# A change to a kernel

A Trainium2 kernel in Tile for eight cores. Each change is traced through the code before it is run; then its result is given, and at the end why.

## The inputs

From the reference program:

~~~python
D_MODEL = 1024
BATCH = 1
SEQ = 1024
DEPTH = 2
GRID_W = 64
CTX_LEN = 256
HEAD_DIM = 64
NA_HEADS = 6
NA_DIM = NA_HEADS * HEAD_DIM
NA_ROWS = 8
NA_COLS = 16
NA_QBLOCK = 16
NA_KSPAN = 32
HG_HEADS = 6
HG_DK = 64
HG_DV = 64
HG_DIM = HG_HEADS * HG_DV
HG_CHUNK = 64
CONV_DIM = 256
CONV_WIDTH = 3
MIX_DIM = NA_DIM + HG_DIM + CONV_DIM
N_EXPERTS = 16
EXPERT_DIM = 512
EC_CAPACITY_FACTOR = 2
ROPE_BASE = 10000.0
NORM_EPS = 1e-6
N_MOD = 6
kernel_name = 'hybrid_na_hgrn2_shortconv_ecmoe_dit'
_drawn_inputs = setup_float32
def setup_float32(seed: int = 0) -> dict:
    key = jax.random.key(0)
    ks = jax.random.split(key, 20)
    nrm = jax.random.normal
    d = D_MODEL
    in_cols = sum(_in_sizes())
    return {
        'x': nrm(ks[0], (BATCH, SEQ, d), jnp.float32),
        'c': nrm(ks[1], (BATCH, d), jnp.float32),
        'ctx': nrm(ks[2], (BATCH, CTX_LEN, d), jnp.float32),
        'c_ctx': nrm(ks[3], (d,), jnp.float32),
        'w_mod': nrm(ks[4], (DEPTH, d, N_MOD * d), jnp.float32) * (0.5 * d ** -0.5),
        'b_mod': 0.02 * nrm(ks[5], (DEPTH, N_MOD * d), jnp.float32),
        'norm1_w': 1.0 + 0.1 * nrm(ks[6], (DEPTH, d), jnp.float32),
        'w_in': nrm(ks[7], (DEPTH, d, in_cols), jnp.float32) * d ** -0.5,
        'na_q_norm': 1.0 + 0.1 * nrm(ks[8], (DEPTH, HEAD_DIM), jnp.float32),
        'na_k_norm': 1.0 + 0.1 * nrm(ks[9], (DEPTH, HEAD_DIM), jnp.float32),
        'na_rpb': 0.5 * nrm(ks[10], (DEPTH, NA_HEADS, 2 * NA_ROWS - 1, 2 * NA_COLS - 1), jnp.float32),
        'hg_lb_logits': nrm(ks[11], (2, DEPTH, HG_HEADS * HG_DK), jnp.float32),
        'hg_norm': 1.0 + 0.1 * nrm(ks[12], (DEPTH, HG_DV), jnp.float32),
        'conv_w': nrm(ks[13], (DEPTH, CONV_WIDTH, CONV_DIM), jnp.float32) * CONV_WIDTH ** -0.5,
        'w_out': nrm(ks[14], (DEPTH, MIX_DIM, d), jnp.float32) * MIX_DIM ** -0.5,
        'norm2_w': 1.0 + 0.1 * nrm(ks[15], (DEPTH, d), jnp.float32),
        'w_router': nrm(ks[16], (DEPTH, d, N_EXPERTS), jnp.float32) * d ** -0.5,
        'w_exp_gate': nrm(ks[17], (DEPTH, N_EXPERTS, d, EXPERT_DIM), jnp.float32) * d ** -0.5,
        'w_exp_up': nrm(ks[18], (DEPTH, N_EXPERTS, d, EXPERT_DIM), jnp.float32) * d ** -0.5,
        'w_exp_down': nrm(ks[19], (DEPTH, N_EXPERTS, EXPERT_DIM, d), jnp.float32) * EXPERT_DIM ** -0.5,
    }
def setup_float32(seed=0):
    import zlib
    import numpy as np
    out = dict(_drawn_inputs(seed))
    spreads = {}
    factors = {'ctx': 2.939, 'na_q_norm': 8.0, 'na_k_norm': 8.0, 'na_rpb': 6.267, 'hg_norm': 3.305}
    for name, (base, spread) in spreads.items():
        noise = np.random.default_rng([zlib.crc32(name.encode()), seed]).standard_normal(out[name].shape)
        drawn = base * np.exp(spread * noise) if base else spread * noise
        out[name] = jnp.asarray(drawn.astype(out[name].dtype))
    for name, factor in factors.items():
        out[name] = (out[name] * factor).astype(out[name].dtype)
    return out
def setup_inputs():
    return {k: jnp.asarray(v).astype(jnp.bfloat16) for k, v in setup_float32(0).items()}
~~~

## The kernel

This version passes the check below. Parts that the changes do not touch are left out, as marked.

~~~python
import numpy as np
import ml_dtypes
import concourse.bass as bass
from concourse import mybir
from concourse.libnrt import PhysicalAddress
from concourse.replica_groups import get_dma_mask_from_physical, logical_to_physical_core_id
BF = mybir.dt.bfloat16
F32 = mybir.dt.float32
AF = mybir.ActivationFunctionType
ALU = mybir.AluOpType
AX = mybir.AxisListType
G8 = [list(range(8))]
T, C, TC = 128, 32, 160
RB = 4
# ... lines 15 to 28 left out
def _tables():
# ... lines 30 to 32 left out
    for m in range(128):
        hb, i = divmod(m, 64)
        blk, j = divmod(i, 16)
        src = hb * 64 + (blk ^ 1) * 16 + j
# ... lines 37 to 40 left out
    same = (s[:, None] // 32) == (s[None, :] // 32)
# ... lines 42 to 54 left out
    for c in range(8):
# ... lines 56 to 72 left out
        for q in range(128):
            r, col = 2 * c + q // 64, q % 64
# ... lines 75 to 82 left out
def kernel(tc, ins, outs):
    nc = tc.nc
    V, S, Gp, PE = nc.vector, nc.scalar, nc.gpsimd, nc.tensor
    tabs = {k: nc.inline_tensor(v, name="tab_" + k) for k, v in _tables().items()}
    pid = nc.partition_id()
    kb = (0xFE40 >> (pid * 2)) % 4
    def exch(items):
        with tc.collective(replica_groups=G8, shared_outs=[it[0] for it in items], sems=len(items)) as cc:
            incs = []
            for sem, (o, i, kind, pat) in zip(cc.sems, items):
                incs.append(cc.remote_dma_broadcast_einops(o, i, remote_sem=sem, **{kind: pat}))
# ... lines 94 to 97 left out
    with es:
        cp = es.enter_context(tc.sbuf_pool(name="cp", bufs=1))
        wp = es.enter_context(tc.sbuf_pool(name="wp", bufs=1))
        xp = es.enter_context(tc.sbuf_pool(name="xp", bufs=1))
        ps = es.enter_context(tc.psum_pool(name="ps", bufs=1))
        def b1(shape=(128, 512), dt=F32):
            return ps.tile(list(shape), dt, name="b1", tag="b1", bufs=4)
        def b2(shape=(128, 1024), dt=F32):
            return ps.tile(list(shape), dt, name="b2", tag="b2", bufs=2)
        def pe_warm(n, src=None):
            pw = b1()[:] if src is None else b2()[:, 0:512]
            src = cbf if src is None else src
            for _ in range(n):
                PE.matmul(pw, lhsT=src[:, 0:128], rhs=src[:, 0:512], start=True, stop=True, skip_group_check=True)
# ... lines 112 to 118 left out
        wrb = cp.tile([128, 2, 8, 16], BF, name="wrb")
# ... lines 120 to 127 left out
        cb2 = cp.tile([128, 256], BF, name="cb2")
# ... lines 129 to 135 left out
        nhalf = cp.tile([128, 1], F32, name="nhalf")
# ... lines 137 to 143 left out
        zp = cp.tile([128, 2, 164], BF, name="zp")
# ... lines 145 to 153 left out
        iota, thr, flip = cb2[:, 0:128], cb2[:, 128:256], cbf[:, 512:640]
# ... lines 155 to 158 left out
        rp = nc.dram_tensor("rp", [2, 26, 6, 128], BF)
        mcd, mcs = [], []
        def sigmoid_(out, in_):
            S.activation(out, in_, AF.Tanh, scale=0.5)
            V.tensor_scalar(out, out, 0.5, 0.5, ALU.mult, ALU.add)
        def rstd_(out, in_, scale):
            V.tensor_scalar(out, in_, scale, 1e-6, ALU.mult, ALU.add)
            return Gp.tensor_tensor(out, out, nhalf[0:out.shape[0]].to_broadcast(list(out.shape)), ALU.pow)
        def load_mc(l, eng):
            mc = cp.tile([128, 2, 6, 8], F32, name="mc", tag="mc", bufs=2)
            for v in range(2):
                eng.dma_start(out=mc[:, v], in_=modd[l][v].rearrange("(s p k) -> p s k", s=6, k=8))
            mcs.append(mc)
        def ring(src, gate=None):
            w = wp.tile([128, 8, 384], BF, name="win", tag="win", bufs=RB)
            n = src.shape[2]
            if gate is not None:
                Gp.tensor_copy(w[0:1, 0, 0:1], gate)
            nc.sync.dma_start(out=w[:, :, 0:n], in_=src)
            return w
        def load_wm(l):
            v_ = ins["w_mod"][l].rearrange("(p k) n -> p k n", k=8)
            return [ring(v_[:, :, 384 * hf:384 * hf + 384]) for hf in range(2)]
        WORD = [1, 4, 5, 0, 2, 6, 3, 8, 9, 7]
        def load_win(l, gate=None, i0=0, i1=10, out=None):
# ... lines 184 to 190 stand in the diff
            return [(ring(v_[:, :, n0:n1]), n0, n1) for n0, n1 in ((0, 384), (384, 768), (768, 1024))]
        def adaln(l, wms, bm, mm):
            nc.scalar.dma_start(out=bm, in_=ins["b_mod"][l:l + 1, :].to_broadcast([2, 768]))
            pm = b2()
            for hf in range(2):
                for k in range(8):
                    PE.matmul(pm[0:2, 512 * hf:512 * hf + 384], lhsT=csil[:, :, k], rhs=wms[hf][:, k], start=(k == 0), stop=(k == 7), skip_group_check=True)
            V.tensor_tensor(mm.rearrange("p (h f) -> p h f", h=2), pm[0:2].rearrange("p (h f) -> p h f", h=2)[:, :, 0:384], bm.rearrange("p (h f) -> p h f", h=2), ALU.add)
            exch([(modd[l][:].rearrange("a (r n) -> a r n", r=8), mm, "repeat", "R a n -> S a R n")])
# ... lines 200 to 210 left out
        with ExitStack() as stk:
# ... lines 212 to 214 left out
            nc.sync.dma_start(out=cvec[:, 0], in_=ins["c"][0].rearrange("(p k) -> p k", k=8))
            nc.sync.dma_start(out=cvec[:, 1], in_=ins["c_ctx"][:].rearrange("(p k) -> p k", k=8))
            v_ = ins["w_mod"][0].rearrange("(p k) n -> p k n", k=8)
            wm0 = [ring(v_[:, :, 0:384])]
            nc.sync.dma_start(out=xb, in_=ins["x"][0])
            nc.sync.dma_start(out=xcb, in_=ins["ctx"][0])
            wm0.append(ring(v_[:, :, 384:768]))
            wins = {0: load_win(0, None, 0, 1)}
            nc.scalar.dma_start(out=bm0, in_=ins["b_mod"][0:1, :].to_broadcast([2, 768]))
            nc.scalar.dma_start(out=cf[:], in_=tabs["cf"][:])
            for n, nm in enumerate(("norm1_w", "norm2_w")):
                nc.scalar.dma_start(out=nw[:, :, n], in_=ins[nm][:].rearrange("l (p k) -> p l k", k=8))
            V.memset(warm[:], 0.0)
            V.memset(nhalf[:], -0.5)
# ... lines 229 to 231 left out
            S.activation(warm[:], warm[:], AF.Tanh)
            sigmoid_(csg[:], cvec[:])
            V.tensor_tensor(csil[:], csg[:], cvec[:], ALU.mult)
            for l in range(2):
                nc.scalar.dma_start(out=zt[6 * l:6 * l + 6].rearrange("h (r q) -> h r q", r=26)[:, 2:17, 48:79], in_=ins["na_rpb"][l])
            for n, nm in enumerate(("na_q_norm", "na_k_norm")):
                for hf in range(2):
                    nc.scalar.dma_start(out=qkw[64 * hf:64 * hf + 64, :, n], in_=ins[nm][:].rearrange("l d -> d l"))
            for z in (vbd, khat):
                Gp.memset(z[:], 0.0)
            for v in range(2):
                Gp.memset(aw3[v][:], 0.0)
            Gp.memset(rst[:], 1.0)
            Gp.memset(rst[:, 0::160], 0.0)
            Gp.memset(rst[:, 128::160], 0.0)
            Gp.memset(rst16[:], 1.0)
            Gp.memset(rst16[:, 0::16], 0.0)
# ... lines 249 to 260 left out
            V.tensor_tensor(mm0.rearrange("p (h f) -> p h f", h=2), pm[0:2].rearrange("p (h f) -> p h f", h=2)[:, :, 0:384], bm0.rearrange("p (h f) -> p h f", h=2), ALU.add)
            (sem,) = cc0.sems
            mo_ = modd[0][:].rearrange("a (r n) -> a r n", r=8)
            cc0.wait_inc(sem, cc0.remote_dma_broadcast_einops(mo_, mm0, remote_sem=sem, repeat="R a n -> S a R n"), acquire=[mo_])
            load_mc(0, nc.sync)
            load_win(0, None, 1, 2, wins[0])
            nc.sync.dma_start(out=cbf[:], in_=tabs["cbf"][:])
            nc.sync.dma_start(out=pcs[:], in_=tabs["pc"][bass.ds(pid, 1)].rearrange("a p f -> (a p) f"))
            load_win(0, None, 2, RB, wins[0])
            for z in (qbd, zp, zed):
                V.memset(z[:], 0.0)
            nc.scalar.dma_start(out=hgw2[:], in_=ins["hg_norm"][:].rearrange("l v -> (l v)").unsqueeze(0).to_broadcast([128, 128]))
            for l in range(2):
                for j in range(3):
                    nc.scalar.dma_start(out=cw_[:, l, j], in_=ins["conv_w"][l, j].rearrange("(b p) -> p b", p=128))
            for l in range(2):
                nc.scalar.dma_start(out=rp[l].rearrange("r h q -> h r q"), in_=zt[6 * l:6 * l + 6].rearrange("h (r q) -> h r q", r=26))
            for d_ in range(2):
                nc.gpsimd.dma_start(out=lg[:, d_], in_=ins["hg_lb_logits"][d_].rearrange("l (b p) -> p l b", p=128))
# ... lines 280 to 288 left out
        for l in range(2):
# ... lines 290 to 293 left out
            def router_w():
                V.tensor_copy(wrf[:], wrb[:, l])
                for v in range(1 if last else 2):
                    V.tensor_tensor(wrs[:, v], wrb[:, l], aco[:, 1, v].unsqueeze(2).to_broadcast([128, 8, 16]), ALU.mult)
            ts_ = cp.tile([128, 2, 16], F32, name="ts", tag="ts")
            def router_b():
                nv = 1 if last else 2
                tb = cp.tile([128, 8, 16], F32, name="tb", tag="tb")
                for v in range(nv):
                    V.tensor_tensor(tb[:], wrf[:], mc[:, v, 3].unsqueeze(2).to_broadcast([128, 8, 16]), ALU.mult)
                    V.tensor_reduce(ts_[:, v], tb[:].rearrange("p k e -> p e k"), AX.X, ALU.add)
            def router_bp():
                nv = 1 if last else 2
                plb = b1()
                PE.matmul(plb[:, 0:16 * nv], lhsT=nhalf[:].to_broadcast([128, 128]), rhs=ts_[:, 0:nv].rearrange("p v e -> p (v e)"), start=True, stop=True, skip_group_check=True)
                S.activation(brow[:, 0:nv], plb[:, 0:16 * nv].rearrange("p (v e) -> p v e", v=nv), AF.Copy, scale=-2.0)
            def router_x(v, np_, xt, xnb, xT):
                for kk in range(2):
# ... lines 312 to 315 left out
                    src = pt[:, 0:4 * np_].rearrange("p (k t) -> p k t", k=4)
                    if kk:
                        V.tensor_copy(dst, src)
                    else:
                        S.activation(dst, src, AF.Copy)
                        S.activation(xnb[:], xt[:], AF.Square, accum_out=rst2[0:np_, v:v + 1])
                return rstd_(rst2[0:np_, v:v + 1], rst2[0:np_, v:v + 1], 1.0 / 1024)
            def router_l(v, np_, xt, xnb, af, xT):
# ... lines 324 to 326 left out
                V.scalar_tensor_tensor(af[:], plg[0:np_, 0:16], rst2[0:np_, v:v + 1], brow[0:np_, v], ALU.mult, ALU.add)
                mxr = cp.tile([128, 2], F32, name="mxr", tag="mxr", bufs=2)
# ... lines 329 to 334 left out
            def layer_params():
              for n in range(2):
                for v in range(2):
                    V.scalar_tensor_tensor(aco[:, n, v], mc[:, v, 3 * n + 1], 1.0, nw[:, l, n], ALU.add, ALU.mult)
            def gate_row(pool, v, n, tag, bufs, eng):
                lo = 2048 + 3072 * n
                np_ = 32 if v else 128
                gr = pool.tile([np_, 1024], F32, name="gr%d" % v, tag=tag, bufs=bufs)
                eng.dma_start(out=gr[:], in_=modd[l][v:v + 1, lo:lo + 1024].to_broadcast([np_, 1024]))
                return gr
            rw, cosw, cw, hgw = rws, cosws, cw_[:, l], hgw2[:, 64 * l:64 * l + 64]
            ex, exd = [], []
            with tc.sbuf_pool(name="ap%d" % l, bufs=1, reuse_waits="tile") as ap:
                def load_toe(hfs, toe=None):
                    if toe is None:
                        toe = ap.tile([128, 60, 64], BF, name="toe", tag="toe")
                    for hf in hfs:
                        v_ = bass.AP(rp[:].tensor, l * 26 * 768, [[1, 64], [768, 26], [128, 6], [1, 64]])
                        nc.sync.dma_start(out=toe[64 * hf:64 * hf + 64].rearrange("p (j h) q -> p j h q", h=6), in_=v_[:, bass.ds(rel1 + (1 - hf), 10), :, :])
                    return toe
                def norm_T(xn, np_, col0, n, v, outs_):
                    for kk in range(2):
# ... lines 357 to 360 left out
                        for k4 in range(4):
                            k = kk * 4 + k4
                            src = pt[:, k4 * np_:(k4 + 1) * np_]
                            dst = outs_[:, k, col0:col0 + np_]
                            if kk:
                                V.tensor_scalar(dst, src, aco[:, n, v, k:k + 1], mc[:, v, 3 * n, k:k + 1], ALU.mult, ALU.add)
                            else:
                                S.activation(dst, src, AF.Identity, scale=aco[:, n, v, k:k + 1], bias=mc[:, v, 3 * n, k:k + 1])
                manual = tc.manual_schedule(engines={ET.SP, ET.Activation, ET.DVE, ET.Pool, ET.PE})
                kall = ap.tile([128, 3, 1024], BF, name="kall", tag="k6", bufs=2)
                kct = ap.tile([128, 3, 256], BF, name="kct")
                vall = ap.tile([128, 8, 384], BF, name="vall", tag="k6", bufs=2)
                vcd = nc.dram_tensor("vcd%d" % l, [256, 384], BF)
                laall = ap.tile([128, 8, 6, 2], F32, name="laall")
                kvall = [ap.tile([128, 8, 6, 64], BF, name="kva%d" % g_, tag="kva%d" % g_) for g_ in range(2)]
                zrcv = ap.tile([128, 8, 8], BF, name="zrcv")
                mo1 = modd[1][:].rearrange("a (r n) -> a r n", r=8)
                attn = tc.collective(replica_groups=G8, shared_outs=[laall[:].rearrange("p r d g -> p r (d g)"), kall[:], kct[:], vcd[:], vall[:], kvall[0][:].rearrange("p r d v -> p r (d v)"), kvall[1][:].rearrange("p r d v -> p r (d v)"), zrcv[:]] + ([] if last else [mo1]), sems=8 if last else 9)
                with ExitStack() as stk:
                    cc = stk.enter_context(attn)
                    stk.enter_context(manual)
                    sems = list(cc.sems)
                    def exch_(items):
                        for o, i, kind, pat in items:
                            sem = sems.pop(0)
                            inc = cc.remote_dma_broadcast_einops(o, i, remote_sem=sem, **{kind: pat})
                            cc.wait_inc(sem, inc, acquire=[o])
# ... lines 388 to 407 stand in the diff
                    if l == 0:
                        pe_warm(8, xb)
                    def pfeat(ci, out):
                        w = wins[l][ci]
                        for b in range(3):
                            for k in range(8):
                                PE.matmul(out[:, b * 160:(b + 1) * 160], lhsT=w[:, k, b * 128:(b + 1) * 128], rhs=hT[:, k, :], start=(k == 0), stop=(k == 7), skip_group_check=True)
                    def ptok(ci):
                        w = wins[l][ci]
                        pl, pc_ = b1(), b1()
                        for k in range(8):
                            PE.matmul(pl[:, 0:384], lhsT=hT[:, k, 0:128], rhs=w[:, k, :], start=(k == 0), stop=(k == 7))
                        for k in range(8):
                            PE.matmul(pc_[0:32, 0:384], lhsT=hT[:, k, 128:160], rhs=w[:, k, :], start=(k == 0), stop=(k == 7))
                        return pl, pc_
                    def f960(name):
                        return ap.tile([128, 960], F32, name=name, tag="f960", bufs=4)
                    def h960(name):
                        return ap.tile([128, 960], BF, name=name, tag="h960", bufs=2)
# ... lines 427 to 443 left out
                    def qk_proj(n, ci):
                        p = b1()
                        pfeat(ci, p)
                        S.activation(qkf[:, 2 * n], p[:, 0:480], AF.Copy)
                        S.activation(sq[:, 480 * n:480 * n + 480], p[:, 0:480], AF.Square)
                    def qk_rot(n):
# ... lines 450 to 453 left out
                        Gp.tensor_tensor(v3(qkf[:, 2 * n]), v3(qkf[:, 2 * n]), cosw[:, n].unsqueeze(1).to_broadcast([128, 3, 160]), ALU.mult)
                        V.tensor_tensor(v3(qkf[:, 2 * n + 1]), v3(prt[:, 0:480]), sinT.unsqueeze(1).to_broadcast([128, 3, 160]), ALU.mult)
                    def gates(d_):
                        h_ = slice(480 * d_, 480 * d_ + 480)
                        if l == 0:
                            V.tensor_scalar(sg[:, h_], sg[:, h_], 0.5, 0.5, ALU.mult, ALU.add)
                        else:
                            for i in range(3 * d_, 3 * d_ + 3):
                                V.tensor_scalar(sg[:, i * 160:(i + 1) * 160], sg[:, i * 160:(i + 1) * 160], omlb[:, i:i + 1], lb[:, i:i + 1], ALU.mult, ALU.add)
# ... lines 463 to 466 left out
                    S.activation(sg[:, 0:480], pz[:, 0:480], AF.Tanh, scale=0.5)
# ... lines 468 to 470 left out
                    S.activation(sg[:, 480:960], pz[:, 512:992], AF.Tanh, scale=0.5)
# ... lines 472 to 474 left out
                    V.tensor_tensor(qkf[:, 3], qkf[:, 3], qkf[:, 2], ALU.add)
# ... lines 476 to 478 left out
                    Gp.tensor_scalar(kk_[:], sg[:], -1.0, 1.0, ALU.mult, ALU.add)
                    V.tensor_tensor_scan(pp[:], rst[:], gl[:], 0.0, ALU.mult, ALU.add)
                    S.activation(rs[:, 1], rs[:, 1], AF.Exp, scale=-0.5)
# ... lines 482 to 486 left out
                    V.tensor_tensor(v6(xi)[:, 0:3, 0:128], tot[:, 0:3, 0:1].to_broadcast([128, 3, 128]), v6(pp)[:, 0:3, 0:128], ALU.subtract)
                    Gp.tensor_tensor(v6(xi)[:, 0:3, 128:160], tot[:, 0:3, 1:2].to_broadcast([128, 3, 32]), v6(pp)[:, 0:3, 128:160], ALU.subtract)
# ... lines 489 to 491 left out
                    Gp.tensor_copy(lam[:], tot)
                    kco = h960("kco")
                    for d_ in (1, 0):
                        h_ = slice(480 * d_, 480 * d_ + 480)
                        V.tensor_tensor(kco[:, h_], kbr[:, h_], kk_[:, h_], ALU.mult)
                    pl, pc_ = ptok(2)
                    S.activation(v_l[:], pl[:, 0:384], AF.Copy)
                    S.activation(v_c[:], pc_[0:32, 0:384], AF.Copy)
                    exch_([
# ... lines 501 to 506 stand in the diff
                    S.activation(rs[:, 0], rs[:, 0], AF.Exp, scale=-0.5)
                    pl, pc_ = ptok(6)
                    S.activation(i_l[:], pl[:, 0:384], AF.Copy)
                    S.activation(i_c[:], pc_[0:32, 0:384], AF.Copy)
                    ptl = b1((128, 6, 128), BF)
                    ptc = b1((32, 6, 128), BF)
                    for d_ in (3, 4, 5, 0, 1, 2):
                        PE.transpose(ptl[:, d_], kco[:, d_ * 160:d_ * 160 + 128], identb)
# ... lines 515 to 519 left out
                    S.activation(kc[:], ptc[0:32], AF.Copy)
                    V.tensor_tensor(qkf[:, 1], qkf[:, 1], qkf[:, 0], ALU.add)
                    summ = ap.tile([128, 2, 6, 64], BF, name="summ", tag="summ")
                    pkc = b2()
                    for g_, (kx, ix) in enumerate(((kl, i_l), (kc, i_c))):
                        for d_ in range(6):
                            for hh in range(2):
                                h = (d_ % 3) * 2 + hh
                                PE.matmul(pkc[64 * hh:64 * hh + 64, 512 * g_ + d_ * 64:512 * g_ + d_ * 64 + 64], lhsT=kx[:, d_, 64 * hh:64 * hh + 64], rhs=ix[:, h * 64:h * 64 + 64], start=True, stop=True, skip_group_check=True)
                    V.tensor_copy(summ[:, 0].rearrange("p d v -> p (d v)"), pkc[:, 0:384])
                    S.activation(summ[:, 1].rearrange("p d v -> p (d v)"), pkc[:, 512:896], AF.Copy)
                    exch_([
# ... lines 532 to 537 stand in the diff
                    ph = b1()
                    pfeat(3, ph)
                    S.activation(hq[:], ph[:, 0:480], AF.Copy, scale=0.125)
                    u_s = ap.tile([128, 2, 160], BF, name="u_s")
                    bg = ap.tile([128, 2, 160], BF, name="bg")
                    cps = []
                    def conv_proj():
                        pa, pb_ = b1(), b1()
# ... lines 546 to 553 stand in the diff
                    V.tensor_tensor(v8(xq, 0), v8(pp, 0), v8(ee, 0)[:, :, 0:1].to_broadcast([128, 60, 8]), ALU.subtract)
                    qe = h960("qe")
                    S.activation(qe[:], xq[:], AF.Exp)
                    kwin = ap.tile([128, 3, 640], BF, name="kwin")
                    vwin = ap.tile([128, 5, 384], BF, name="vwin")
                    Gp.tensor_copy(kwin[:], kall[:, :, bass.ds(kb * 128, 640)])
                    for c in range(4):
                        Gp.tensor_copy(vbd[32 * c:32 * c + 32, :, c], i_l[32 * c:32 * c + 32, :].rearrange("p (h v) -> p h v", h=6))
                    xc = xp.tile([128, 6, 4, 32], F32, name="xc", tag="wu1")
                    Gp.tensor_tensor(xc[:, 0:3], vc5(pp)[:, 0:3, 0:4, 31:32].to_broadcast([128, 3, 4, 32]), vc5(pp)[:, 0:3, 0:4], ALU.subtract)
                    Gp.tensor_tensor(xc[:, 3:6], vc5(ee)[:, 3:6, 0:4], vc5(ee)[:, 3:6, 0:4, 0:1].to_broadcast([128, 3, 4, 32]), ALU.subtract)
                    ct = ap.tile([128, 6, 8], F32, name="ct")
                    Gp.tensor_tensor(ct[:, :, 0:4], vc5(pp)[:, :, 0:4, 31], vc5(ee)[:, :, 0:4, 0], ALU.subtract)
                    Gp.tensor_copy(ct[:, 0:3, 4:8], vc5(ee)[:, 0:3, 0:4, 0])
                    Gp.tensor_tensor(ct[:, 3:6, 4:8], tot[:, 3:6, 0:1].to_broadcast([128, 3, 4]), vc5(pp)[:, 3:6, 0:4, 31], ALU.subtract)
                    ntg = 1 if last else 2
                    wl = ap.tile([128, 2, 6, 16], F32, name="wl", tag="sgm", bufs=2)
                    for d_, (pl_, pc2) in ((0, (8, 0)), (1, (0, 8))):
                        q3 = slice(3 * d_, 3 * d_ + 3)
                        for g_, pos in ((0, pl_), (1, pc2)):
                            for tg in range(ntg):
                                V.tensor_tensor(wl[:, tg, q3, pos:pos + 8], laall[:, :, q3, g_].rearrange("p r d -> p d r"), segm[:, tg, q3, pos:pos + 8], ALU.mult)
                    w2 = ap.tile([128, 2, 6, 16], F32, name="w2", tag="sgm", bufs=2)
                    nw_ = ntg * 96
                    f2 = lambda t_: t_[:].rearrange("p g d s -> p (g d s)")[:, 0:nw_]
                    V.tensor_tensor_scan(f2(w2), rst16[:, 0:nw_], f2(wl), 0.0, ALU.mult, ALU.add)
                    we = ap.tile([128, 2, 6, 16], F32, name="we", tag="Y")
                    for tg in range(ntg):
                        V.tensor_tensor(we[:, tg, 0:3], w2[:, tg, 0:3, 15:16].to_broadcast([128, 3, 16]), w2[:, tg, 0:3], ALU.subtract)
# ... lines 583 to 590 left out
                    def khat_part(d_):
# ... lines 592 to 595 left out
                        for b in range(4):
                            n = 8 * (b + 1) if d_ == 0 else 32 - 8 * b
                            dst = X[:, o_:o_ + 15 * n].rearrange("p (c s) -> p c s", s=n)
                            eng = Gp if (b == 1 if d_ == 0 else b == 2) else V
                            if d_ == 0:
                                ref = v32(ee, 0)[:, :, 8 * b:8 * b + 1].to_broadcast([128, 15, n])
                                eng.tensor_tensor(dst, ref, v32(pp, 0)[:, :, 0:n], ALU.subtract)
                                k0 = 0
                            else:
                                ref = v32(pp, 1)[:, :, 8 * b + 7:8 * b + 8].to_broadcast([128, 15, n])
                                eng.tensor_tensor(dst, v32(xi, 1)[:, :, 8 * b:32], ref, ALU.subtract)
                                k0 = 8 * b
                            regs.append((b, n, o_, k0))
                            o_ += 15 * n
                        return X, Y, regs
                    def khat_mul(d_, X, Y, regs):
                        for b, n, o_, k0 in regs:
                            eng = Gp if (b == 2 if d_ == 0 else b == 1) else V
# ... lines 614 to 620 left out
                    def na_a(h):
                        pr, hh = h // 2, h % 2
                        rr = slice(64 * hh, 64 * hh + 64)
                        sp = b2()
                        q_ = qkT[rr, pr, 0:128]
                        PE.matmul(sp[:, 0:512], lhsT=q_, rhs=kwin[rr, pr, 0:512], start=True, stop=False, skip_group_check=True)
                        PE.matmul(sp[:, 512:640], lhsT=q_, rhs=kwin[rr, pr, 512:640], start=True, stop=False, skip_group_check=True)
                        for lh, rh in ((flip, toe[:, h::6]), (identb, nam[:].rearrange("p (j q) -> p j q", q=64))):
                            for n0, n1 in ((0, 512), (512, 640)):
                                PE.matmul(sp[:, n0:n1], lhsT=lh, rhs=rh[:, n0 // 64:n1 // 64], start=False, stop=lh is identb, skip_group_check=True)
                        PE.matmul(sp[:, 640:896], lhsT=q_, rhs=kct[rr, pr], start=True, stop=True, skip_group_check=True)
                        sps[h] = sp
                    def na_r(h):
                        sp = sps[h]
                        nm = ap.tile([128, 1], F32, name="nm", tag="nm", bufs=3)
                        V.tensor_reduce(nm[:], sp[:, 0:896], AX.X, ALU.max)
                        V.tensor_scalar(nm[:], nm[:], -0.125, None, ALU.mult)
                        pb = ap.tile([128, 896], BF, name="pb", tag="pb", bufs=2)
                        S.activation(pb[:], sp[:, 0:896], AF.Exp, scale=0.125, bias=nm[:], accum_out=sums[:, h:h + 1])
                        pbs[h] = pb
                    pts = {}
                    def na_t(h, on_v):
# ... lines 643 to 646 left out
                        pt = ap.tile([128, 7, 128], BF, name="pt", tag="pt", bufs=2)
                        if on_v:
                            V.tensor_copy(pt[:], ptp[:])
                        else:
                            S.activation(pt[:], ptp[:], AF.Copy)
# ... lines 652 to 657 left out
                    CH = ((0, 4, 1, 5), (2, 4, 3, 5))
# ... lines 659 to 661 left out
                    def ctx_s():
# ... lines 663 to 665 left out
                        for n in range(8):
                            g_, i = n // 4, n % 4
                            h = CH[g_][i]
                            pr, hh = h // 2, h % 2
                            rr = slice(64 * hh, 64 * hh + 64)
                            PE.matmul(sp[32 * i:32 * i + 32, 256 * g_:256 * g_ + 256], lhsT=qkT[rr, pr, 128:160], rhs=kct[rr, pr], start=True, stop=True, skip_group_check=True, tile_position=(64 * hh, 32 * i))
                        nm = ap.tile([128, 2], F32, name="nmc", tag="nm", bufs=3)
# ... lines 673 to 676 left out
                        for g_ in range(2):
                            S.activation(pb[:, g_], sp[:, 256 * g_:256 * g_ + 256], AF.Exp, scale=0.125, bias=nm[:, g_:g_ + 1], accum_out=sm[:, g_:g_ + 1])
                        cpb[0] = pb, sm
                    def ctx_n():
# ... lines 681 to 684 left out
                        for g_ in range(2):
                            V.tensor_scalar(pb[:, g_], pb[:, g_], sm[:, g_:g_ + 1], None, ALU.mult)
# ... lines 687 to 692 left out
                    def ctx_p():
# ... lines 694 to 697 left out
                        for h in range(6):
                            g_ = 0 if h in CH[0] else 1
                            i = CH[g_].index(h)
                            for j in range(2):
                                PE.matmul(pco[0:32, h * 64:h * 64 + 64], lhsT=pt[:, 2 * g_ + j, 32 * i:32 * i + 32], rhs=vct[:, j, h * 64:h * 64 + 64], start=(j == 0), stop=(j == 1), skip_group_check=True)
                        V.tensor_copy(mixc[:, 0:384], pco[0:32, 0:384])
                    kv = ap.tile([128, 6, 4, 64], BF, name="kv", tag="k6", bufs=2)
                    ptb = ap.tile([128, 6, 2, 128], BF, name="ptb", tag="ptb")
                    def gm_(d2):
                        if d2 == 1:
                            return gmask.unsqueeze(2).to_broadcast([128, 2, 2, 128])
                        return gmask[:, d2 // 2:d2 // 2 + 1].unsqueeze(2).to_broadcast([128, 2, 2, 128])
# ... lines 710 to 719 left out
                    def wk_mul(tg, d_, gi, eng, tag="f960", bufs=4):
                        q3 = slice(3 * d_, 3 * d_ + 3)
                        plan = ((0, 8 if d_ == 0 else 0), (1, 0 if d_ == 0 else 8)) if tg == 0 else ((1, 0 if d_ == 0 else 8),)
                        g_, pos = plan[gi]
                        wk = ap.tile([128, 8, 3, 64], BF, name="wk", tag=tag, bufs=bufs)
                        eng.tensor_tensor(wk[:], kvall[g_][:, :, q3], wb[:, tg, q3, pos:pos + 8].rearrange("p d r -> p r d").unsqueeze(3).to_broadcast([128, 8, 3, 64]), ALU.mult)
# ... lines 726 to 728 left out
                        for r in range(8):
                            PE.matmul(out[:, d_ * 192:d_ * 192 + 192], lhsT=identb, rhs=wk[:, r].rearrange("p d v -> p (d v)"), start=(gi == 0 and r == 0), stop=(gi == n - 1 and r == 7), skip_group_check=True)
                    mm_ = f960("mm") if not last else None
                    mm_ = mm_ if last else mm_[0:2, 0:768]
                    def ada1(hf):
                        if last:
                            return
                        pm = b1()
# ... lines 737 to 771 stand in the diff
                        V.tensor_tensor(
                            qbd[r].rearrange("p d c b h t -> p (d c b) h t")[:, :, hh].rearrange("p (d q) t -> p d q t", d=2),
                            qe[r].rearrange("p (d q t) -> p d q t", d=2, t=8),
# ... lines 775 to 800 stand in the diff
                    S.activation(kbl_[:, 0:768], xc[:].rearrange("p d c s -> p (d c s)"), AF.Exp)
                    ce = ap.tile([128, 6, 8], F32, name="ce")
                    S.activation(ce[:], ct[:], AF.Exp)
                    dch, pcl = ce[:, :, 0:4], ce[:, :, 4:8]
                    qin = ap.tile([128, 960], BF, name="qin")
                    S.activation(qin[:], xr[:], AF.Exp)
                    gla_scores(0)
                    na_t(2, False)
                    na_a(4)
# ... lines 810 to 812 left out
                    V.tensor_tensor(qin[:].rearrange("p (d f) -> p d f", d=2), qin[:].rearrange("p (d f) -> p d f", d=2), hq[:].unsqueeze(1).to_broadcast([128, 2, 480]), ALU.mult)
                    na_r(4)
                    ctx_n()
                    wk_mul(0, 0, 1, Gp if last else V)
# ... lines 817 to 821 left out
                    S.activation(klb[:], ptl[:], AF.Copy)
                    na_t(3, False)
                    na_a(5)
                    for d2 in range(3):
# ... lines 826 to 830 left out
                        S.activation(kv[:, 2 * d2:2 * d2 + 2].rearrange("p d c v -> p (d c v)"), pkv[:], AF.Copy)
                    gla_scores(2)
                    na_r(5)
                    ada1(1)
                    if not last:
# ... lines 836 to 842 left out
                        V.tensor_tensor(ptcc.rearrange("p (d q) t -> p d q t", d=2), pscc[0:32, 0:384].rearrange("p (d q t) -> p d q t", d=2, t=32), gmask[0:32, :, 0:32].unsqueeze(2).to_broadcast([32, 2, 6, 32]), ALU.mult)
                    qc = ap.tile([128, 6, 4, 32], BF, name="qc")
                    Gp.tensor_tensor(qc[:], qin[:].rearrange("p (d c s) -> p d c s", d=6, c=5)[:, :, 0:4], pcl.unsqueeze(3).to_broadcast([128, 6, 4, 32]), ALU.mult)
                    if not last:
                        wk_mul(1, 0, 0, Gp, "X", 1)
                        wk_mul(1, 1, 0, Gp, "k6", 2)
                    for e in range(2):
                        ex.append((xp.tile([128, 8, 512], BF, name="wg%d" % e, tag="wg%d" % e), xp.tile([128, 8, 512], BF, name="wu%d" % e, tag="wu%d" % e)))
                        for w, nm in zip(ex[e], ("w_exp_gate", "w_exp_up")):
                            Gp.tensor_copy(w[0:1, 0, 0:1], zrcv[0:1, 0, 0:1])
                            nc.sync.dma_start(out=w[:], in_=ins[nm][l, e].rearrange("(p k) n -> p k n", k=8))
# ... lines 854 to 863 left out
                    for d_ in range(2):
                        q3 = slice(3 * d_, 3 * d_ + 3)
                        od = (0, 1, 2, 3) if d_ == 0 else (3, 2, 1, 0)
                        Gp.tensor_copy(slb[:, q3, 0], kv[:, q3, od[0]])
                        for i in range(1, 3):
                            Gp.tensor_tensor(slb[:, q3, i], slb[:, q3, i - 1], dch[:, q3, od[i]:od[i] + 1].to_broadcast([128, 3, 64]), ALU.mult)
                            Gp.tensor_tensor(slb[:, q3, i], slb[:, q3, i], kv[:, q3, od[i]], ALU.add)
# ... lines 871 to 874 left out
                    V.tensor_copy(zed[:, 1:9], zrcv[:])
                    zsel = ap.tile([128, 3, 2, 4], BF, name="zsel")
                    V.tensor_copy(zsel[:], zed[:, bass.ds(pid, 3)].rearrange("p r (b i) -> p r b i", b=2))
                    for i, (col, sl_, e_) in enumerate(((0, 0, 1), (129, 2, 0), (130, 0, 3), (163, 2, 2))):
                        V.tensor_copy(zp[:, :, col], zsel[:, sl_, :, e_])
                    for b in range(2):
                        ya = ap.tile([128, 162], F32, name="ya", tag="ya", bufs=1)
                        V.tensor_scalar(ya[:], zp[:, b, 1:163], cw[:, 1, b:b + 1], None, ALU.mult)
                        V.scalar_tensor_tensor(ya[:], zp[:, b, 0:162], cw[:, 0, b:b + 1], ya[:], ALU.mult, ALU.add)
                        V.scalar_tensor_tensor(ya[:], zp[:, b, 2:164], cw[:, 2, b:b + 1], ya[:], ALU.mult, ALU.add)
                        V.tensor_tensor(mixT[:, 6 + b, 0:128], ya[:, 0:128], bg[:, b, 0:128], ALU.mult)
                        V.tensor_tensor(mixTc[:, 6 + b], ya[:, 130:162], bg[:, b, 128:160], ALU.mult)
# ... lines 887 to 889 left out
                    def gla_stats(np_, p):
                        y1 = ap.tile([128, 6, 64], F32, name="y1", tag="sgm", bufs=2)
# ... lines 892 to 991 left out
            with tc.sbuf_pool(name="ep%d" % l, bufs=1, reuse_waits="tile") as ap:
# ... lines 993 to 1002 left out
                with ExitStack() as stk:
# ... lines 1004 to 1006 left out
                    def exch_(o, i, kind, pat):
                        sem = sems.pop(0)
                        inc = cc.remote_dma_broadcast_einops(o, i, remote_sem=sem, **{kind: pat})
                        cc.wait_inc(sem, inc, acquire=[o])
# ... lines 1011 to 1030 left out
                        at = ap.tile([96, 128], BF, name="at", tag="at", bufs=2)
# ... lines 1032 to 1039 left out
                    def rank_j(row, aw, rk, e, j, nj, lt, on_pool=False):
                        col = aw[:, j, e:e + 1]
# ... lines 1042 to 1278 left out
                with ExitStack() as stk:
# ... lines 1280 to 1295 left out
                    for q, qs in enumerate(quarts):
                        for j2 in range(4):
# ... lines 1298 to 1301 left out
                            dst, src = ysnd[:, 2 * j2:2 * j2 + 2, qs], py[:].rearrange("p (j f) -> p j f", j=2)
# ... lines 1303 to 1363 left out
~~~

## The check

Each version is built for the chip and then run in the instruction-level simulator with its race detector on. The run must end, and the outputs must be finite and agree with the reference within bounds. A version can fail by a data race, a semaphore race, a deadlock, NaN or inf, wrong values, a read of memory that it has not written, or a refusal by the build. The simulator fills memory that was never written with NaN and refuses most reads of bytes that still belong to an earlier tile. Tile gives a tile its slot at its first write; tiles of one tag take their slots in the order in which the code first writes them, while other ready work may be reordered; a deadlock over slots is found when the kernel is built.

## Change 1, to the kernel above

~~~diff
--- before.py
+++ after.py
@@ -184,7 +184,7 @@
             v_ = ins["w_in"][l].rearrange("(p k) n -> p k n", k=8)
             out = {} if out is None else out
             for i, ci in list(enumerate(WORD))[i0:i1]:
-                out[ci] = ring(v_[:, :, ci * 384:(ci + 1) * 384], gate if i < RB else None)
+                out[ci] = ring(v_[:, :, ci * 384:(ci + 1) * 384], gate if i == i0 else None)
             return out
         def load_wo(l):
             v_ = ins["w_out"][l].rearrange("(b p) n -> p b n", p=128)
@@ -388,20 +388,13 @@
                     hT = ap.tile([128, 8, 160], BF, name="hT", tag="hT")
                     layer_params()
                     if l == 0:
+                        load_win(0, None, RB, RB + 3, wins[0])
                         nc.sync.dma_start(out=nam[:], in_=tabs["nam"][bass.ds(pid, 1)].rearrange("a p f -> (a p) f"))
-                    if l == 0:
                         bm_ = ap.tile([2, 768], BF, name="bm", tag="slb")
                         nc.sync.dma_start(out=bm_[:], in_=ins["b_mod"][1:2, :].to_broadcast([2, 768]))
                     toe = load_toe((0,) if l == 0 else (0, 1))
-                    if l == 0:
-                        load_win(0, None, RB, RB + 2, wins[0])
-                        load_toe((1,), toe)
-                        load_win(0, None, RB + 2, 10, wins[0])
-                    wos = load_wo(l)
-                    if l == 0:
-                        wm1 = load_wm(1)
-                        nc.sync.dma_start(out=cb2[:], in_=tabs["cb2"][:])
-                        nc.sync.dma_start(out=wrb[:].rearrange("p l k e -> p l (k e)"), in_=ins["w_router"][:].rearrange("l (p k) e -> p l (k e)", k=8))
+                    if l:
+                        wos = load_wo(l)
                     for v in (0, 1):
                         norm_T((xn0, xn0c)[v], (128, 32)[v], 128 * v, 0, v, hT)
                     setup_params(l)
@@ -501,6 +494,11 @@
                         (laall[:].rearrange("p r d g -> p r (d g)"), lam[:].rearrange("p d g -> p (d g)"), "repeat", "R p f -> S p R f"),
                         (kall[:], qkT[:, 3:6, 0:128], "repeat", "R p b t -> S p b (R t)"),
                         (kct[:], qkT[:, 3:6, 128:160], "repeat", "R p b t -> S p b (R t)"),
+                    ])
+                    if l == 0:
+                        Gp.tensor_copy(toe[64:65, 0, 0:1], nhalf[64:65])
+                        load_toe((1,), toe)
+                    exch_([
                         (vcd[:], v_c[:], "repeat", "R p f -> S (R p) f"),
                         (vall[:], v_l[:], "repeat", "R p f -> S p R f"),
                     ])
@@ -532,6 +530,12 @@
                         (kvall[0][:].rearrange("p r d v -> p r (d v)"), summ[:, 0].rearrange("p d v -> p (d v)"), "repeat", "R p f -> S p R f"),
                         (kvall[1][:].rearrange("p r d v -> p r (d v)"), summ[:, 1].rearrange("p d v -> p (d v)"), "repeat", "R p f -> S p R f"),
                     ])
+                    if l == 0:
+                        load_win(0, nhalf[0:1], RB + 3, 10, wins[0])
+                        wos = load_wo(l)
+                        wm1 = load_wm(1)
+                        nc.sync.dma_start(out=cb2[:], in_=tabs["cb2"][:])
+                        nc.sync.dma_start(out=wrb[:].rearrange("p l k e -> p l (k e)"), in_=ins["w_router"][:].rearrange("l (p k) e -> p l (k e)", k=8))
                     V.tensor_tensor(qkT[:, 0:3].rearrange("p b t -> p (b t)"), qkf[:, 1], rs[:, 0], ALU.mult)
                     V.tensor_tensor(ee[:, 0:480], pp[:, 0:480], gl[:, 0:480], ALU.subtract)
                     S.activation(ee[:, 480:960], xi[:, 480:960], AF.Copy)
@@ -546,8 +550,6 @@
                         pfeat(8, pa)
                         pfeat(9, pb_)
                         cps.extend((pa, pb_))
-                    if not last:
-                        conv_proj()
                     xq = f960("xq")
                     v8 = lambda t_, d_: t_[:, 480 * d_:480 * d_ + 480].rearrange("p (c s) -> p c s", s=8)
                     V.tensor_tensor(v8(xq, 1), v8(pp, 1)[:, :, 7:8].to_broadcast([128, 60, 8]), v8(xi, 1), ALU.subtract)
@@ -737,35 +739,45 @@
                         for k in range(8):
                             PE.matmul(pm[0:2, 0:384], lhsT=csil[:, :, k], rhs=wm1[hf][:, k], start=(k == 0), stop=(k == 7), skip_group_check=True)
                         V.tensor_tensor(mm_[:, 384 * hf:384 * hf + 384], pm[0:2, 0:384], bm_[:, 384 * hf:384 * hf + 384], ALU.add)
+                    def conv_block():
+                        S.activation(u_s[:].rearrange("p b t -> p (b t)"), cps[1][:, 160:480], AF.Copy)
+                        S.activation(bg[:].rearrange("p b t -> p (b t)"), cps[0][:, 0:320], AF.Copy)
+                        for b, src in ((0, cps[0][:, 320:480]), (1, cps[1][:, 0:160])):
+                            V.tensor_tensor(zp[:, b, 1:129], src[:, 0:128], u_s[:, b, 0:128], ALU.mult)
+                            V.tensor_tensor(zp[:, b, 131:163], src[:, 128:160], u_s[:, b, 128:160], ALU.mult)
+                        zs = ap.tile([128, 2, 4], BF, name="zs")
+                        for i, col in enumerate((1, 128, 131, 162)):
+                            V.tensor_copy(zs[:, :, i], zp[:, :, col])
+                        exch_([(zrcv[:], zs[:].rearrange("p b i -> p (b i)"), "repeat", "R p f -> S p R f")])
+                    gsil = []
+                    def gate_proj():
+                        pl, pc_ = ptok(7)
+                        for np_, p in ((128, pl), (32, pc_)) if not last else ((128, pl),):
+                            sgm = ap.tile([128, 384], F32, name="sgm", tag="sgm", bufs=2)
+                            S.activation(sgm[0:np_], p[0:np_, 0:384], AF.Tanh, scale=0.5)
+                            gs = ap.tile([128, 6, 64], F32, name="gs%d" % np_, tag="gs%d" % np_)
+                            gsil.append((gs, sgm, np_, p))
+                    def gate_mul():
+                        for gs, sgm, np_, p in gsil:
+                            V.scalar_tensor_tensor(sgm[0:np_], sgm[0:np_], 1.0, p[0:np_, 0:384], ALU.add, ALU.mult)
+                    def gate_norm():
+                        for gs, sgm, np_, p in gsil:
+                            Gp.tensor_tensor(gs[0:np_], sgm[0:np_].rearrange("p (h v) -> p h v", h=6), hgw[0:np_].unsqueeze(1).to_broadcast([np_, 6, 64]), ALU.mult)
+                        gsil[:] = [g_[0] for g_ in gsil]
                     na_a(0)
                     if last:
                         conv_proj()
+                    na_r(0)
+                    na_a(1)
                     if last:
-                        na_r(0)
-                    S.activation(u_s[:].rearrange("p b t -> p (b t)"), cps[1][:, 160:480], AF.Copy)
-                    S.activation(bg[:].rearrange("p b t -> p (b t)"), cps[0][:, 0:320], AF.Copy)
-                    if not last:
-                        na_r(0)
-                    na_a(1)
-                    for b, src in ((0, cps[0][:, 320:480]), (1, cps[1][:, 0:160])):
-                        V.tensor_tensor(zp[:, b, 1:129], src[:, 0:128], u_s[:, b, 0:128], ALU.mult)
-                        V.tensor_tensor(zp[:, b, 131:163], src[:, 128:160], u_s[:, b, 128:160], ALU.mult)
-                    zs = ap.tile([128, 2, 4], BF, name="zs")
-                    for i, col in enumerate((1, 128, 131, 162)):
-                        V.tensor_copy(zs[:, :, i], zp[:, :, col])
-                    exch_([(zrcv[:], zs[:].rearrange("p b i -> p (b i)"), "repeat", "R p f -> S p R f")])
+                        conv_block()
                     y1_ = khat_part(1)
                     na_r(1)
                     V.tensor_copy(vwin[:], vall[:, bass.ds(kb, 5), :])
                     S.activation(y1_[1][:], y1_[0][:], AF.Exp)
                     na_t(0, False)
-                    pl, pc_ = ptok(7)
-                    gsil = []
-                    for np_, p in ((128, pl), (32, pc_)) if not last else ((128, pl),):
-                        sgm = ap.tile([128, 384], F32, name="sgm", tag="sgm", bufs=2)
-                        S.activation(sgm[0:np_], p[0:np_, 0:384], AF.Tanh, scale=0.5)
-                        gs = ap.tile([128, 6, 64], F32, name="gs%d" % np_, tag="gs%d" % np_)
-                        gsil.append((gs, sgm, np_, p))
+                    if last:
+                        gate_proj()
                     khat_mul(1, *y1_)
                     for hh in range(2):
                         r = slice(64 * hh, 64 * hh + 64)
@@ -775,26 +787,32 @@
                             hq[r].rearrange("p (q t) -> p q t", t=8).unsqueeze(1).to_broadcast([64, 2, 60, 8]), ALU.mult)
                     if l == 0:
                         V.tensor_scalar(hgw2[:], hgw2[:], 0.5, None, ALU.mult)
-                    for gs, sgm, np_, p in gsil:
-                        V.scalar_tensor_tensor(sgm[0:np_], sgm[0:np_], 1.0, p[0:np_, 0:384], ALU.add, ALU.mult)
+                    if last:
+                        gate_mul()
                     y0_ = khat_part(0)
                     S.activation(y0_[1][:], y0_[0][:], AF.Exp)
                     na_a(2)
                     na_r(2)
                     na_p(0)
+                    if not last:
+                        conv_proj()
+                        conv_block()
                     xr = xp.tile([128, 960], F32, name="xr", tag="wg1")
                     Gp.tensor_tensor(v32(xr, 0), v32(pp, 0), v32(ee, 0)[:, :, 0:1].to_broadcast([128, 15, 32]), ALU.subtract)
                     Gp.tensor_tensor(v32(xr, 1), v32(pp, 1)[:, :, 31:32].to_broadcast([128, 15, 32]), v32(ee, 1), ALU.subtract)
                     na_t(1, False)
-                    for gs, sgm, np_, p in gsil:
-                        Gp.tensor_tensor(gs[0:np_], sgm[0:np_].rearrange("p (h v) -> p h v", h=6), hgw[0:np_].unsqueeze(1).to_broadcast([np_, 6, 64]), ALU.mult)
-                    gsil = [g_[0] for g_ in gsil]
+                    if last:
+                        gate_norm()
                     khat_mul(0, *y0_)
                     na_a(3)
                     na_r(3)
                     ctx_s()
                     ada1(0)
                     na_p(1)
+                    if not last:
+                        gate_proj()
+                        gate_mul()
+                        gate_norm()
                     wk_mul(0, 0, 0, Gp if last else V)
                     kbl_ = h960("kbl")
                     kbl = kbl_[:, 0:768].rearrange("p (d t) -> p d t", d=6)
~~~

### Trace

1. Hunks, in the diff's order.
- `load_win`: the gate goes to `i == i0` only, where it went to every `i < RB`. This touches ring tag `win`, `bufs=RB` = 4.
- Start of attention, l = 0: ring loads 4, 5, 6 go first on SP, then `nam`, `bm_` and `toe` half 0. The other loads leave, and `load_wo` stays here only for l = 1.
- First exchange list: split in two; between the parts come a Pool write to `toe[64:65, 0, 0:1]` and the `toe` half 1 load.
- After the `kvall` exchange, l = 0: `load_win(0, nhalf[0:1], 7, 10)`, `load_wo`, `load_wm(1)`, `cb2`, `wrb`.
- `conv_proj()` leaves its early place for l = 0.
- `conv_block`, `gate_proj`, `gate_mul`, `gate_norm` become functions. For l = 0, conv runs after `na_p(0)` and the gate projection after `na_p(1)`, which follows `ada1(0)`. Touched: tags `b1`, `sgm`, `gs*`, `win`, and `zp`, `zs`, `zrcv`.

2. Gate operands. `Gp.tensor_copy(toe[64:65, 0, 0:1], nhalf[64:65])` copies [1, 1] F32 to BF, SBUF to SBUF on partition 64, which Pool may do since it touches no PSUM. `V.memset(nhalf[:], -0.5)` writes the source in the setup. The copy names the same `toe` bytes as the later DMA of half 1, so Tile orders DMA after copy, and the DMA overwrites the marker. Half 0's DMA covers partitions 0–63 only, so the two loads are disjoint. Closed.

3. Ring order at l = 0, numbering tiles in code order. `WORD = [1, 4, 5, 0, 2, 6, 3, 8, 9, 7]`.
- #0, #1: `wm0`.
- #2 ci1, #3 ci4, #4 ci5, #5 ci0 (setup loads 0 to 3).
- #6 ci2, #7 ci6, #8 ci3 (the new load 4..7).
- #9 ci8, #10 ci9, #11 ci7 (load 7..10).
- #12, #13, #14: the three `load_wo` pieces (0–384, 384–768, 768–1024).
- #15, #16: `load_wm(1)`.
The sequence equals the old one; only the places of issue move. Tile #n can be written once n − 3 earlier tiles have been released.

4. First trips. #6 needs three releases: `wm0` twice and one of ci1, ci4, ci5, ci0. #8 needs five. The readers of these words are projections whose text is partly left out (lines 427 to 497), but `ptok(2)` for #6 is printed after them and `ptok(6)` for #7 after that. `nam`, `bm_` and `toe` half 0 now queue on SP behind #8; their printed readers, `na_a` and `ada1`, come later than every first projection. No cycle shows here.

5. Middle trip. Does Pool stick at the gate of #9? `Gp.tensor_copy(w[0:1, 0, 0:1], gate)` is that tile's first write, so Pool waits for six releases. Candidates before it in code: `wm0` twice, ci1, ci4, ci5, ci0, ci2, ci6, which is eight. #10 needs seven and #11 needs eight, so all three get slots without anything printed later. #12 needs nine: ci3 is freed by `pfeat(3, ph)`, next on PE. Those close with the line `pfeat(3, ph)`.

6. Last trips. #13 needs ten releases and #14 eleven: these come from `pfeat(8, pa)` and `pfeat(9, pb_)` in `conv_proj()`, which for l = 0 runs after `na_p(0)`. SP merely waits there; `na_a`, `na_r`, `na_t` and `na_p` up to `na_p(0)` read no ring tile that is still outstanding in the printed bodies. So #14 is written.

7. #15, `wm1[0]`, needs twelve releases. By the end of `conv_proj()` the released tiles are #0 to #10, eleven in all. The four slots then hold:
- #11 ci7, not yet read;
- #12, #13, #14, the output weights `wos`.
The output weights serve the projection of the mix, and `mixT` columns are still to be written far below (`V.tensor_tensor(mixT[:, 6 + b, 0:128], ...)`), so they cannot be freed first. The only other candidate is ci7, whose sole printed reader is `pl, pc_ = ptok(7)` inside `gate_proj`.

8. Where does `ptok(7)` stand against the reader of #15? For l = 0 the code runs `ctx_s()`, `ada1(0)`, `na_p(1)`, then `gate_proj()`. `ada1(0)` does not return early, since `last` is false at l = 0 while `mm_` is made for it. Its first matmul is `PE.matmul(pm[0:2, 0:384], lhsT=csil[:, :, k], rhs=wm1[hf][:, k], ...)` with hf = 0, which needs #15 loaded. So `ada1(0)` waits for the DMA of #15, that DMA waits for ci7's slot, and ci7 is read after `ada1(0)`.

9. Could PE run `ptok(7)` early and break the circle? `manual_schedule(engines={..., ET.PE})` takes in PE, so its code order holds. Even apart from that, `pm = b1()` and the tiles of `ptok(7)`, also `b1()`, share tag `b1`, and tiles of one tag are first written in code order: `pm`'s first write, the stuck matmul, must precede `pl`'s. The circle stands on either ground. The Trainium skill's page on TensorE likewise states that matmuls start and complete in program order, only weight loads being pulled ahead.

10. Why the old text did not meet this: `ptok(7)` stood after `na_t(0, False)`, well before `ada1(0)`, so the twelfth release came first. #16 could then take the slot that `ada1(0)` freed from #15, in time for `ada1(1)`.

11. Remaining places. `conv_block` reads `cps` after `conv_proj()` fills it in both layers, and `zrcv` is read by the expert weight gates only later. `gsil[:] = [...]` mutates the list in place, so the name needs no rebinding, and `gate_mul` and `gate_norm` follow `gate_proj` in both layers. In l = 1, `load_wo` stays early and `ada1` returns, so that layer has no such circle. The exchange list keeps its order of outputs, so the popped semaphores keep their pairing.

12. Weighing. No printed line shows a race, a wrong value or an illegal operand. The slot circle at l = 0 is certain: `ada1(0)` → `wm1[0]` → slot of ci7 → `ptok(7)` → after `ada1(0)`. A cycle over slots should be found when the kernel is built, and the forecast is a deadlock.

Verdict before the run: it deadlocks (chance of passing: 3 in 100).

### Result

The version deadlocked.

~~~text
concourse.bass_interp.DeadlockException: Deadlock detected!
Tile win_611 (needed by I-612, InstDMACopy from kernel.py::177) is waiting for a slot of tag 'win' (without tag= or offset=, a tile's tag is its name) of pool 'wp' (bufs=4); all of that tag's slots are held by win_603, win_605, win_607, win_609.
If the tiles on a line above must be live at the same time, raise bufs= for their tag or give some of them another tag.
Core 0, ins I-614, InstDMACopy from kernel.py::177 deadlocked waiting for instruction I-612, InstDMACopy from kernel.py::177 to start in instruction I-614
Core 0, ins I-615, InstDMACopy from kernel.py::537 deadlocked waiting for instruction I-614, InstDMACopy from kernel.py::177 to start in instruction I-615
Core 0, ins I-616, InstDMACopy from kernel.py::538 deadlocked waiting for instruction I-615, InstDMACopy from kernel.py::537 to start in instruction I-616
Core 0, ins I-884, InstMatmult from kernel.py::740 deadlocked waiting for instruction I-612, InstDMACopy from kernel.py::177 to complete in instruction I-884
Core 0, ins I-885, InstMatmult from kernel.py::740 deadlocked waiting for instruction I-612, InstDMACopy from kernel.py::177 to complete in instruction I-885
Core 0, ins I-885, InstMatmult from kernel.py::740 deadlocked waiting for instruction I-884, InstMatmult from kernel.py::740 to start in instruction I-885
Core 0, ins I-886, InstMatmult from kernel.py::740 deadlocked waiting for instruction I-885, InstMatmult from kernel.py::740 to start in instruction I-886
Core 0, ins I-887, InstMatmult from kernel.py::740 deadlocked waiting for instruction I-886, InstMatmult from concourse/kernel
~~~

## Trying a fix

Steps 7 and 8 found this circle. `win_611`, needed by I-612 at line 177, is `wm1[0]`; `win_603` to `win_609` are ci7 and the three `wos` pieces. I-884 at line 740 is `ada1(0)` waiting for I-612. `ptok(7)` must precede it. The message is cut inside I-887.

~~~diff
--- before.py
+++ after.py
@@ -808,5 +808,4 @@
                     na_r(3)
                     ctx_s()
-                    ada1(0)
                     na_p(1)
                     if not last:
@@ -814,4 +813,5 @@
                         gate_mul()
                         gate_norm()
+                    ada1(0)
                     wk_mul(0, 0, 0, Gp if last else V)
                     kbl_ = h960("kbl")
~~~

`ptok(7)` now frees ci7 before `ada1(0)` needs `wm1[0]`, and `ada1(0)` frees that slot for `wm1[1]` before `ada1(1)`. `mm_` is still written before the `wk` tile of tag `f960`. The order in tag `b1` changes: the gate pair comes before `pm`, and `gate_mul` releases the pair without needing `pm`. The remaining risk is a fault of the moved convolution or gate projection that the deadlock hid, in left-out lines; it seems the smaller chance. Chance of passing: 80 in 100.

The patched version passed the check.

The run confirms that the version passes once `ada1(0)` stands behind `gate_norm()`; the patched version was not run on a chip. The patch cures the fault and keeps every hunk. It gives up the place of `ada1(0)` ahead of `na_p(1)`, so its matmuls also follow the gate projection on PE. Calling `gate_proj()` and `gate_mul()` for layer 0 in their old places would also free ci7, but would take back that move; that form was not run.

## Why change 1 failed

A ring slot is free only when the readers of its tile have run, and PE keeps the written order under `manual_schedule`, a rule that rests on Tile and on the code. The last reader that can free a slot must therefore stand ahead of the first reader of the tile that waits for it. Before the change `ptok(7)` stood behind `na_t(0, False)`, far ahead of `ada1(0)`.

On a chip. The build stops while the instructions are being ordered, so no program exists and nothing reaches a chip.

The trace in hindsight. The forecast was right and by the right cause. Steps 7 and 8 decided it, and they hold. The patched version moves only `ada1(0)` and passes, which bears out that circle and shows no second fault behind it.

The result supports step 7 on the `wos` pieces, whose readers are in left-out lines, since all four slots are reported as held. Step 4 rested partly on left-out projections (the reads of words 1, 4, 5 and 0); the ring got past them, which supports it. Step 9's PE order fits I-885 waiting for I-884 to start.

To carry over. When a change moves a reader of a ring tile later, number the ring's tiles in write order and count the releases that each later load needs; a load must not depend on a release that can come only after the first reader of that load, whether it stands behind that reader on the same engine or waits for it by another path.
